# A change to a kernel

A Trainium2 kernel in Tile for eight cores. Each change is traced through the code before it is run; then its result is given, and at the end why.

## The inputs

From the reference program:

~~~python
D_MODEL = 1024
BATCH = 1
SEQ = 256
DEPTH = 2
CHUNK = 64
N_MIXERS = 2
N_HEADS = 16
HEAD_DIM = D_MODEL // N_HEADS
IDX_HEADS = 8
IDX_DIM = 64
TOPK_MAX = 256
Q_BLOCK = 128
ATTN_SPLITS = (D_MODEL, 2 * D_MODEL, 3 * D_MODEL,
               3 * D_MODEL + IDX_HEADS * IDX_DIM,
               3 * D_MODEL + IDX_HEADS * IDX_DIM + IDX_DIM)
ATTN_PROJ = 3 * D_MODEL + IDX_HEADS * IDX_DIM + IDX_DIM + IDX_HEADS
SSM_WIDTH = D_MODEL
SSM_GROUP = 16
SSM_GROUPS = SSM_WIDTH // SSM_GROUP
SSM_STATE = 64
SSM_GROUP_BLOCK = 16
D_FF = 2816
CONV_WIDTH = 3
EPS = 1e-6
kernel_name = 'hybrid_dsa_s5_convffn_adaln'
_drawn_inputs = setup_float32
def setup_float32(seed: int = 0) -> dict:
    key = jax.random.key(0)
    ks = jax.random.split(key, 24)
    f32 = jnp.float32
    n_attn = (DEPTH + 1) // 2
    n_ssm = DEPTH // 2
    G, P, GS = SSM_GROUPS, SSM_STATE, SSM_GROUP
    def nrm(k, shape, std):
        return std * jax.random.normal(k, shape, f32)
    lam_im_base = math.pi * jnp.arange(P, dtype=f32)
    return {
        'x': nrm(ks[0], (BATCH, SEQ, D_MODEL), 1.0),
        'c': nrm(ks[1], (BATCH, D_MODEL), 1.0),
        'mod_w': nrm(ks[2], (DEPTH, D_MODEL, 6 * D_MODEL), 0.5 * D_MODEL ** -0.5),
        'mod_b': nrm(ks[3], (DEPTH, 6 * D_MODEL), 0.02),
        'norm_mix_g': 1.0 + nrm(ks[4], (DEPTH, D_MODEL), 0.02),
        'norm_ffn_g': 1.0 + nrm(ks[5], (DEPTH, D_MODEL), 0.02),
        'attn_w_in': nrm(ks[6], (n_attn, D_MODEL, ATTN_PROJ), D_MODEL ** -0.5),
        'attn_w_out': nrm(ks[7], (n_attn, D_MODEL, D_MODEL), D_MODEL ** -0.5),
        'ssm_w_in': nrm(ks[8], (n_ssm, D_MODEL, SSM_WIDTH), D_MODEL ** -0.5),
        'ssm_lam_re': -0.5 + nrm(ks[9], (n_ssm, G, P), 0.01),
        'ssm_lam_im': lam_im_base + nrm(ks[10], (n_ssm, G, P), 0.01),
        'ssm_log_dt': jax.random.uniform(ks[11], (n_ssm, G), f32,
                                         minval=math.log(1e-3), maxval=math.log(1e-1)),
        'ssm_b_re': nrm(ks[12], (n_ssm, G, P, GS), (2.0 * GS) ** -0.5),
        'ssm_b_im': nrm(ks[13], (n_ssm, G, P, GS), (2.0 * GS) ** -0.5),
        'ssm_c_re': nrm(ks[14], (n_ssm, G, GS, P), 0.5),
        'ssm_c_im': nrm(ks[15], (n_ssm, G, GS, P), 0.5),
        'ssm_d': nrm(ks[16], (n_ssm, G, GS), 1.0),
        'ssm_w_glu': nrm(ks[17], (n_ssm, SSM_WIDTH, 2 * D_MODEL), SSM_WIDTH ** -0.5),
        'ffn_w_up': nrm(ks[18], (DEPTH, D_MODEL, 2 * D_FF), D_MODEL ** -0.5),
        'ffn_conv_w': nrm(ks[19], (DEPTH, CONV_WIDTH, 2 * D_FF), CONV_WIDTH ** -0.5),
        'ffn_conv_b': nrm(ks[20], (DEPTH, 2 * D_FF), 0.02),
        'ffn_w_down': nrm(ks[21], (DEPTH, D_FF, D_MODEL), D_FF ** -0.5),
        'final_g': 1.0 + nrm(ks[22], (D_MODEL,), 0.02),
    }
def setup_float32(seed=0):
    import zlib
    import numpy as np
    out = dict(_drawn_inputs(seed))
    spreads = {}
    factors = {'norm_mix_g': 2.717,
     'norm_ffn_g': 6.643,
     'ssm_lam_re': 200.0,
     'ffn_conv_b': 7.192,
     'final_g': 24.568,
     'ssm_lam_im': 64.0,
     'ssm_log_dt': 64.0,
     'ssm_b_re': 64.0,
     'ssm_b_im': 64.0,
     'ssm_c_re': 64.0,
     'ssm_c_im': 64.0}
    for name, (base, spread) in spreads.items():
        noise = np.random.default_rng([zlib.crc32(name.encode()), seed]).standard_normal(out[name].shape)
        drawn = base * np.exp(spread * noise) if base else spread * noise
        out[name] = __import__('jax').numpy.asarray(drawn.astype(out[name].dtype))
    for name, factor in factors.items():
        out[name] = (out[name] * factor).astype(out[name].dtype)
    return out
def setup_inputs():
    return {k: jnp.asarray(v).astype(jnp.bfloat16) for k, v in setup_float32(0).items()}
~~~

## The kernel

This version passes the check below. Parts that the changes do not touch are left out, as marked.

~~~python
import numpy as np
import ml_dtypes
from concourse import mybir, bass
BF = mybir.dt.bfloat16
F16 = mybir.dt.float16
F32 = mybir.dt.float32
ACT = mybir.ActivationFunctionType
ALU = mybir.AluOpType
AX = mybir.AxisListType
G8 = [list(range(8))]
ALLAX = ("core_a", "core_b", "hbm")
NEG = -1.0e30
EPS = 1e-6
LCH = 4
NCH = 64
def input_shard_spec():
    return {
        "c": (None, ALLAX),
        "mod_w": (None, ALLAX, None),
        "ssm_w_in": (None, None, ALLAX),
        "ssm_lam_re": (None, ALLAX, None),
        "ssm_lam_im": (None, ALLAX, None),
# ... lines 23 to 30 left out
def _ap(t, off, dims):
    b = t[:]
    return bass.AP(b.tensor, b.offset + off, [list(b.ap[0])] + [list(d) for d in dims])
def kernel(tc, ins, outs):
    nc = tc.nc
    out = outs[0]
    V, S, T, P = nc.vector, nc.scalar, nc.tensor, nc.gpsimd
    SYNC = mybir.DependencyInfo(mybir.DependencyClass.Sync, mybir.DependencyReason.DATA)
# ... lines 39 to 65 left out
    NF = f32c.shape[1]
# ... lines 67 to 77 left out
    with es:
        es.enter_context(nc.allow_non_contiguous_dma(reason="small parameter loads"))
        es.enter_context(tc.manual_schedule(engines={mybir.EngineType.Activation, mybir.EngineType.SP, mybir.EngineType.PE, mybir.EngineType.DVE}))
        wp = es.enter_context(tc.sbuf_pool(name="wp", bufs=1))
        ps = es.enter_context(tc.psum_pool(name="ps", bufs=3))
        p2 = es.enter_context(tc.psum_pool(name="p2", bufs=2))
        pp = es.enter_context(tc.psum_pool(name="pp", bufs=1))
        wk = es.enter_context(tc.sbuf_pool(name="wk", bufs=2))
        cnt = [0]
        def bank(dt=F32, pool=None):
            cnt[0] += 1
            n = 512 if dt == F32 else 1024
            return (pool or ps).tile([128, n], dt, name=f"bk{cnt[0]}", tag="bank")
        def banks2():
            cnt[0] += 1
            return p2.tile([128, 2, 512], F32, name=f"bb{cnt[0]}", tag="bank2")
        def sb(shape, dt, name, tag=None):
            return wp.tile(shape, dt, name=name, **({"tag": tag} if tag else {}))
        def after(a, b):
            tc.add_manual_dep(a.ins, b.ins.name, SYNC)
        paced = []
        def load(out, in_, pace=True):
            d = nc.sync.dma_start(out=out, in_=in_)
            if pace:
                if len(paced) >= 2:
                    after(d, paced[-2])
                paced.append(d)
            return d
        def exchange(*moves):
            with tc.collective(replica_groups=G8, shared_outs=[m[1] for m in moves], sems=len(moves)) as cc:
                incs = []
                for (kind, o, i, pat), sem in zip(moves, cc.sems):
                    incs.append(cc.remote_dma_broadcast_einops(o, i, remote_sem=sem, **{kind: pat}))
                for (kind, o, i, pat), sem, inc in zip(moves, cc.sems, incs):
                    cc.wait_inc(sem, inc, acquire=[o])
        AG = "R p f -> S p R f"
        A2A = "R P S F -> S P R F"
        jobs = []
        def pump(n):
            while n and jobs:
                try:
                    next(jobs[0])
                    n -= 1
                except StopIteration:
                    jobs.pop(0)
        def drain(j):
            if j in jobs:
                jobs.remove(j)
            for _ in j:
                pass
        wsrc = sb([128, 512], BF, "wsrc")
        V.memset(wsrc[:], 0.0)
        def warm(n):
            b = bank(pool=pp)
            for _ in range(n):
                T.matmul(b[:], wsrc[:, 0:128], wsrc[:], start=True, stop=True)
        cT = sb([128, 1], BF, "cT")
        nc.sync.dma_start(out=cT[:], in_=ins["c"].rearrange("a p -> p a"))
# ... lines 136 to 142 left out
        ce = sb([128, 1], F32, "ce")
        S.activation(ce[:], cT[:], ACT.Exp, scale=-1.0)
        xr = sb([128, 2, 1024], BF, "xr", "wout")
        nc.scalar.dma_start(out=xr[:], in_=ins["x"][0].rearrange("(a p) f -> p a f", p=128))
        id16 = sb([128, 128], F16, "id16")
        nc.scalar.dma_start(out=id16[:], in_=c_i16[:, :])
        for i in range(2):
# ... lines 150 to 159 left out
        lrow = sb([8, 4, 64], BF, "lrow")
        wqkv = sb([128, 3, 8, 128], BF, "wqkv", "wdn1")
        idb = bfk[:, 0:128]
        repb = bfk[0:32, 128:256]
# ... lines 164 to 181 left out
        V.memset(cwT[:].rearrange("p a b -> p (a b)"), 0.0)
        qz = sb([128, 8, 128], F16, "qz")
        V.memset(qz[:].rearrange("p a b -> p (a b)"), 0.0)
        cond = sb([128, 1], F32, "cond")
        V.tensor_scalar(ce[:], ce[:], 1.0, None, op0=ALU.add)
        V.reciprocal(cond[:], ce[:])
        V.tensor_tensor(cond[:], cond[:], cT[:], op=ALU.mult)
        c2 = sb([128, 2], F16, "c2")
        V.tensor_copy(c2[:, 0:1], cond[:])
        V.tensor_tensor(c2[:, 1:2], cond[:], c2[:, 0:1], op=ALU.subtract)
# ... lines 192 to 196 left out
        mv = lambda l, i: modT[:, 48 * l + 8 * i:48 * l + 8 * i + 8]
        def mod_mm(l, t0, t1, pool=None):
            n = t1 - t0
            pm = bank(pool=pool)
            pv = pm[:, 0:2 * n].rearrange("p (t two) -> p t two", two=2)
            for t in range(n):
                T.matmul(pv[:, t, :], mw[l][:, (t0 + t) * 128:(t0 + t + 1) * 128], c2[:], start=True, stop=True)
            return pv
        def mod_red(sp, pv):
            return V.tensor_reduce(sp[:], pv, axis=AX.X, op=ALU.add)
        def mod_reduce(ev, n, l0):
            red = wk.tile([128, 96], F32, name=f"red{l0}", tag="red")
            V.tensor_reduce(red[:, 0:n], ev[:].rearrange("p r n -> p n r"), axis=AX.X, op=ALU.add)
            V.tensor_tensor(modT[:, l0:l0 + n], red[:, 0:n], rowsT[:, l0:l0 + n], op=ALU.add)
        xT = sb([128, 8, 32], F32, "xT")
        xt_ = bank(BF)
        for k in range(8):
            T.transpose(xt_[:, 32 * k:32 * k + 32], xo[:, k * 128:(k + 1) * 128], idb[0:32, 0:32])
        V.tensor_copy(xT[:].rearrange("p k t -> p (k t)"), xt_[:, 0:256])
        sp0 = sb([128, 16], F32, "sp0")
        g0 = mod_red(sp0, mod_mm(0, 0, 16, pp))
        for i in range(3):
            l_ = nc.sync.dma_start(out=widx[:, 2 + 2 * i:4 + 2 * i], in_=awin[:, 2 + 2 * i:4 + 2 * i, 3072:3656])
            if i == 0:
                after(l_, g0)
        for i in (1,):
            load(wqkv[:, i], awin[:, :, bass.ds(pid * 128 + 1024 * i, 128)])
        nc.sync.dma_start(out=f32k[:], in_=c_f32[:, :])
        admt = sb([32, 256], F32, "admt")
        nc.sync.dma_start(out=admt[:], in_=c_adm[bass.ds(pid, 1), :, :].rearrange("a p f -> (a p) f"))
        nc.sync.dma_start(out=rows[16:32, 1, :], in_=ins["norm_ffn_g"].rearrange("l (k p) -> (l k) p", p=128))
        nc.sync.dma_start(out=rows[32:40, 1, :], in_=ins["final_g"].rearrange("(k p) -> k p", p=128))
        nc.sync.dma_start(out=ldt[:], in_=ins["ssm_log_dt"][0].partition_broadcast(128))
        for i in range(2):
# ... lines 231 to 238 left out
        def bct(a, n=8):
            return a.unsqueeze(2).to_broadcast([128, n, 32])
        def bck(a, n=8):
            return a.unsqueeze(1).to_broadcast([128, n, 32])
        def rstd_of(x, tag, precise=False, mid=None):
            sq = wk.tile([128, 8, 32], F32 if precise else BF, name=f"sq{tag}", tag="xa" if precise else "sq")
            S.activation(sq[:], x[:], ACT.Square)
            b = bank()
            if precise:
                s1 = wk.tile([128, 32], F32, name=f"s1{tag}", tag="ln")
                V.tensor_reduce(s1[:], sq[:].rearrange("p k t -> p t k"), axis=AX.X, op=ALU.add)
                T.matmul(b[:, 0:32], onesf[:], s1[:], start=True, stop=True)
            else:
                for k in range(8):
                    T.matmul(b[:, 0:32], onesb, sq[:, k, :], start=(k == 0), stop=(k == 7))
            ln = wk.tile([128, 32], F32, name=f"ln{tag}", tag="ln")
            r = wk.tile([128, 32], F32, name=f"rs{tag}", tag="rs")
            if mid:
                mid()
            S.activation(ln[:], b[:, 0:32], ACT.Ln, bias=epst[:])
            S.activation(r[:], ln[:], ACT.Exp, scale=-0.5)
            return r
        ssq = [sb([128, 1], F32, f"ssq{a}") for a in range(2)]
        jk = [sb([128, 1024], BF, f"jk{a}", f"rv{a}") for a in range(2)]
        def square(a):
            S.activation(jk[a][:], xr[:, a], ACT.Square, accum_out=ssq[a][:])
        r0 = rstd_of(xT, "a0", precise=True, mid=lambda: square(0))
        square(1)
        xn = sb([128, 8, 32], F32, "xn")
        V.tensor_tensor(xn[:], xT[:], bck(r0[:]), op=ALU.mult)
        rt = bank(BF)
        T.transpose(rt[:, 0:96], rows[0:96, 0, :], idb[0:96, 0:96])
        T.transpose(rt[:, 96:112], rows[0:16, 1, :], idb[0:16, 0:16])
        V.tensor_copy(rowsT[:, 0:112], rt[:, 0:112])
        xnp = [banks2() for a in range(2)]
        rdg = [sb([128, 128], F16, f"rdg{a}") for a in range(2)]
        for a in range(2):
            S.activation(ssq[a][:], ssq[a][:], ACT.Ln, bias=epst[:], scale=1.0 / 1024)
            S.activation(ssq[a][:], ssq[a][:], ACT.Exp, scale=-0.5)
        def rdiag(a):
            V.tensor_scalar(rdg[a][:], id16[:], ssq[a][:], None, op0=ALU.mult)
        xnv = lambda k: xnp[k // 4][:, (k // 2) % 2, 256 * (k % 2):256 * (k % 2) + 256]
        NP_ = LCH + 1
        MAGIC = 12582912.0
        I2PI = float(np.float32(1.0 / (2 * np.pi)))
        TWOPI = 6.2831845
        lam = sb([128, 2, 8], F32, "lam")
# ... lines 286 to 301 left out
        BD = sb([128, LCH, 8, 16], BF, "BD")
        def frac(dst, src, n):
            V.tensor_scalar(n, src, MAGIC, MAGIC, op0=ALU.add, op1=ALU.subtract)
            V.tensor_tensor(dst, src, n, op=ALU.subtract)
        def trig():
            lt = bank(BF, pp)
            T.transpose(lt[:, 0:8], lrow[:].rearrange("g a p -> g (a p)")[:, 0:128], idb[0:8, 0:8])
            T.transpose(lt[:, 8:16], lrow[:].rearrange("g a p -> g (a p)")[:, 128:256], idb[0:8, 0:8])
            S.activation(dtt[:], ldt[:], ACT.Exp)
            V.tensor_copy(lam[:].rearrange("p a g -> p (a g)"), lt[:, 0:16])
            yield
# ... lines 313 to 316 left out
            V.tensor_tensor(mag[:], rho[:].unsqueeze(2).to_broadcast([128, 8, NP_]),
                            jrow[:, 0:NP_].unsqueeze(1).to_broadcast([128, 8, NP_]), op=ALU.mult)
            S.activation(mag[:], mag[:], ACT.Exp)
            yield
            nn = sb([128, 8], F32, "nn")
# ... lines 322 to 352 left out
        def b16(a):
            return a.unsqueeze(2).to_broadcast([128, 8, 16])
        def pairs(x):
            return x.rearrange("p (q b) c -> p q b c", b=2)
        bb = sb([128, 2, 8, 16], F32, "bb")
        Wf = sb([128, NP_, 8, 16], BF, "Wf")
        def ssm_prep():
# ... lines 360 to 415 left out
            MT = sb([128, LCH, 8, 16], BF, "MT")
# ... lines 417 to 430 left out
            bv = b[:, 0:512].rearrange("p (k c) -> p k c", k=LCH)
            S.copy(Mt_[:, :, 0:128], bv)
            S.copy(Mt_[:, :, 128:192], bv[:, :, 0:64])
            for b_ in range(2):
                S.activation(Mz[:, b_], Mt_[:], ACT.Copy, scale=pmask[:, b_:b_ + 1])
            w1 = sb([128, NP_, 8, 16], F32, "w1")
            w2 = sb([128, NP_, 8, 16], F32, "w2")
            def ozd(a, t):
                return _ap(Oz, (a * 8 * LCH + t) * 32, [[2 * LCH * 32, 4], [LCH * 32 + 16, 2], [1, 16]])
            for k in range(NP_):
# ... lines 441 to 445 left out
                if k:
                    S.copy(ozd(0, k - 1), pairs(Wf[:, k]))
                yield
            for k in range(1, NP_):
# ... lines 450 to 454 left out
                yield
            jobs.append(lags())
            yield
        def lags():
            V.tensor_copy(_ap(bz, 0, [[64, 4], [48, 2], [1, 16]]), pairs(bb[:, 0]))
            yield
            pkk = bank(pool=pp)
            for g in range(8):
                q = 32 * (g // 2)
# ... lines 464 to 479 left out
        j_cang = turns(psi, NCH, [c[:] for c in cang])
        jobs.append(j_trig)
        mod_reduce(ev0, 16, 0)
        m0 = sb([128, 8], F32, "m0")
        V.scalar_tensor_tensor(m0[:], mv(0, 1), 1.0, gmix(0), op0=ALU.add, op1=ALU.mult)
# ... lines 485 to 487 left out
        V.tensor_tensor(h32[:], h32[:], bct(mv(0, 0)), op=ALU.add)
        hown = sb([128, 2, 8, 32], F16, "hown")
        rdiag(1)
        V.tensor_copy(hown[:, 0], h32[:])
        ho_ = V.tensor_tensor(hown[:, 1], h32[:], hown[:, 0], op=ALU.subtract)
        for k in range(8):
            for a in range(2):
                T.matmul(xnv(k)[:, 128 * a:128 * a + 128], xr[:, a, 128 * k:128 * k + 128], rdg[a][:], start=True, stop=True)
        hall0 = sb([128, 8, 256], F16, "hall0", "hall0")
        def hmod(k):
            S.activation(hall0[:, k], xnv(k), ACT.Identity, bias=modT[:, k:k + 1], scale=m0[:, k:k + 1])
        for k in range(4):
            hmod(k)
# ... lines 501 to 504 left out
        for k in range(8):
            for a in range(2):
                T.matmul(pkv[64 * a:64 * a + 64], widx[:, k, 512:576], hown[:, :, k, :], start=(k == 0), stop=(k == 7), skip_group_check=True)
        for m in range(4):
            for k in range(8):
# ... lines 510 to 516 left out
        qik = sb([128, 4, 32], F32, "qik")
        kiv = sb([128, 32], F32, "kiv")
        kall = sb([128, 256], F32, "kall", "t1a")
        V.tensor_copy(tlo[:, 4, :], pkv[:, 1, :])
        kv_ = V.tensor_tensor(kiv[:], pkv[:, 0, :], tlo[:, 4, :], op=ALU.add)
        exchange(("repeat", kall[:].rearrange("p (r t) -> p r t", r=8), kiv[:], AG))
        for k in range(4, 8):
            hmod(k)
        V.tensor_copy(tlo[:, 0:4, :], piv[:, 0:4, 1, :])
        V.tensor_tensor(qik[:], piv[:, 0:4, 0, :], tlo[:, 0:4, :], op=ALU.add)
        rt2 = bank(BF, pp)
        T.transpose(rt2[:, 0:40], rows[0:40, 1, :], idb[0:40, 0:40])
        wi = sb([32, 8], F32, "wi")
        S.copy(wi[:], pw[0:32, 16:24])
        T.matmul(pw[:, 0:8], selT, wi[:], start=True, stop=True)
        V.tensor_copy(rowsT[:, 112:136], rt2[:, 16:40])
        wtmp = sb([128, 2, 8], F32, "wtmp")
        V.tensor_tensor(wtmp[:], pw[:, 0:8].unsqueeze(1).to_broadcast([128, 2, 8]), hmask, op=ALU.mult)
        wsel = sb([128, 2], F32, "wsel")
        V.tensor_reduce(wsel[:], wtmp[:], axis=AX.X, op=ALU.add)
        selw = sb([128, 2, 32], F32, "selw")
        for a in range(2):
            V.tensor_scalar(selw[:, a, :], selm, wsel[:, a:a + 1], None, op0=ALU.mult)
        l_ = load(wqkv[:, 2], awin[:, :, bass.ds(pid * 128 + 2048, 128)])
        after(l_, ho_)
        load(wqkv[:, 0], awin[:, :, bass.ds(pid * 128, 128)])
        crow = sb([16, 352], BF, "crow")
        crw = sb([128, 4, 64], BF, "crw")
        cre = ins["ssm_c_re"][0].rearrange("g c p -> (g c) p")
        cim = ins["ssm_c_im"][0].rearrange("g c p -> (g c) p")
        dcol = sb([128, 1], BF, "dcol")
        distt = sb([64, 256], F16, "distt")
        diagt = sb([64, 4, 128], F16, "diagt")
        wout = sb([128, 8, 1024], BF, "wout", "wout")
        wo_ = ins["attn_w_out"][0].rearrange("(k p) c -> p k c", p=128)
        wup = [sb([128, 2, 8, 352], BF, f"wup{l}") for l in range(2)]
        wdn = [sb([128, 3, 1024], BF, f"wdn{l}", f"wdn{l}") for l in range(2)]
        def load_up(l):
            uw = ins["ffn_w_up"][l].rearrange("(k p) c -> p k c", p=128)
            for kh in range(2):
                for h in (1, 0):
                    small(2)
                    load(wup[l][:, h, 4 * kh:4 * kh + 4, :], uw[:, 4 * kh:4 * kh + 4, bass.ds(pid * 352 + 2816 * h, 352)])
        def load_dn(l, gate):
            a = load(wdn[l][:, 0:2, :], ins["ffn_w_down"][l, 0:256, :].rearrange("(k p) c -> p k c", p=128))
            if gate is not None:
                after(a, gate)
            load(wdn[l][0:96, 2, :], ins["ffn_w_down"][l, 256:352, :])
        wssm = sb([128, 8, 128], BF, "wssm")
        smalls = [(distt[32 * i:32 * i + 32, :], c_dist[bass.ds(pid * 32, 32), :]) for i in range(2)]
        smalls.append((diagt[:], c_diag[:, :, :]))
        for h in range(2):
            smalls.append((crow[6 * h:6 * h + 6, :], ins["ffn_conv_w"].rearrange("l j c -> (l j) c")[:, bass.ds(pid * 352 + 2816 * h, 352)]))
            smalls.append((crow[12 + 2 * h:14 + 2 * h, :], ins["ffn_conv_b"][:, bass.ds(pid * 352 + 2816 * h, 352)]))
        smalls += [(bA[0:64], bre), (bA[64:128], bim), (bB[0:64], bim), (bB[64:128], bre)]
        smalls += [(crw[:, i, :], src) for i, src in enumerate((cre, cim, cim, cre))]
        smalls.append((dcol[:], ins["ssm_d"][0].rearrange("g c -> (g c)").unsqueeze(1)))
        def small(n=1):
            for _ in range(n):
                if smalls:
                    o, i = smalls.pop(0)
                    nc.sync.dma_start(out=o, in_=i)
        for i in range(2):
            load(mw[0][:, 2048 + 2048 * i:4096 + 2048 * i], ins["mod_w"][0][:, 2048 + 2048 * i:4096 + 2048 * i])
            small(2)
        for i in range(4):
            load(wout[:, 2 * i:2 * i + 2], wo_[:, 2 * i:2 * i + 2])
            small(1)
        load_up(0)
        for i in range(3):
            load(mw[1][:, 2048 * i:2048 * i + 2048], ins["mod_w"][1][:, 2048 * i:2048 * i + 2048])
        load_dn(0, None)
        load(wssm[:], ins["ssm_w_in"][0].rearrange("(k p) c -> p k c", p=128))
        pump(6)
        rl = sb([128, 2, 256], F32, "rl", "t2c")
        pl = [bank(), bank(pool=pp)]
        for a in range(2):
            T.matmul(pl[a][:, 0:256], qik[64 * a:64 * a + 64], kall[64 * a:64 * a + 64, :], start=True, stop=True)
        S.activation(rl[:, 0, :], pl[0][:, 0:256], ACT.Relu)
        V.tensor_scalar(rl[:, 1, :], pl[1][:, 0:256], 0.0, None, op0=ALU.max)
        kvs = sb([128, 3, 256], F16, "kvs")
        vT = sb([128, 256], F16, "vT")
        pk = bank()
        psc = banks2()[:, 0]
        for k in range(8):
            if k == 4:
                for a in range(2):
                    T.matmul(psc[0:32, 0:256], selw[:, a, :], rl[:, a, :], start=(a == 0), stop=(a == 1))
            T.matmul(pk[:, 0:256], wqkv[:, 1, k, :], hall0[:, k], start=(k == 0), stop=(k == 7))
        work = sb([32, 256], F32, "work")
        V.tensor_tensor(work[:], psc[0:32, 0:256], admt[:], op=ALU.add)
        S.copy(kvs[:, 0], pk[:, 0:256])
        pv_ = bank()
        for k in range(8):
            T.matmul(pv_[:, 0:256], wqkv[:, 2, k, :], hall0[:, k], start=(k == 0), stop=(k == 7))
        S.copy(vT[:], pv_[:, 0:256])
        pq = bank()
        for k in range(8):
            T.matmul(pq[:, 0:256], wqkv[:, 0, k, :], hall0[:, k], start=(k == 0), stop=(k == 7))
        pvt = bank(F16)
        for kt in range(2):
            T.transpose(pvt[:, 128 * kt:128 * kt + 128], vT[:, 128 * kt:128 * kt + 128], id16[:])
        vg = S.copy(kvs[:, 1], pvt[:, 0:256])
        S.activation(kvs[:, 2], pq[:, 0:256], ACT.Copy, scale=0.125)
        sp1 = sb([128, 32], F32, "sp1")
        ev1 = sb([128, 8, 32], F32, "ev1")
        pvb = mod_mm(0, 16, 48)
        kall_ = sb([128, 8, 256], F16, "kall_", "kall_")
        vall = sb([128, 8, 256], F16, "vall", "vall")
        qall = sb([128, 8, 32], F16, "qall")
        exchange(("repeat", kall_[:], kvs[:, 0], AG),
                 ("repeat", vall[:], kvs[:, 1], AG),
                 ("rearrange", qall[:], kvs[:, 2].rearrange("p (r t) -> p r t", r=8), A2A),
                 )
        NT = (128, 128, 96)
        cws = sb([128, 3, 2, 2], F32, "cws")
        def conv_rows():
            ct_ = bank(BF, pp)
            for i, n in enumerate(NT):
                T.transpose(ct_[0:n, 16 * i:16 * i + 16], crow[:, 128 * i:128 * i + n], idb[0:16, 0:16])
            V.tensor_copy(cwT[:, 0:2, :].rearrange("p a b -> p (a b)"), ct_[:, 0:32])
            yield
            V.tensor_copy(cwT[0:96, 2, :], ct_[0:96, 32:48])
            yield
            V.tensor_reduce(cws[:], cwT[:, :, 0:12].rearrange("p i (h l j) -> p i h l j", h=2, l=2), axis=AX.X, op=ALU.add)
            yield
        class Prep:
            def __init__(self, l):
                self.l = l
                self.dgs = sb([128, 3, 2, 3, 128], BF, f"dgs{l}", "dgs")
                self.zs = [[sb([128, 258], BF, f"zs{l}{i}{half}", f"zs{i}{half}") for half in range(2)] for i in range(3)]
                self.bias = sb([128, 3, 2], F32, f"fb{l}")
                self.shb = sb([128, 8], BF, f"shbf{l}")
                self.m = sb([128, 8], F32, f"mscf{l}")
            def taps(self):
                l = self.l
                for i, n in enumerate(NT):
                    for half in (1, 0):
                        for j in range(3):
                            c_ = cwT[0:n, i, 6 * half + 3 * l + j:6 * half + 3 * l + j + 1]
                            S.activation(self.dgs[0:n, i, half, j, 0:n], idb[0:n, 0:n], ACT.Copy, scale=c_)
                            yield
            def shift(self):
                l = self.l
                V.tensor_copy(self.shb[:], mv(l, 3))
                yield
                pbz = bank(pool=pp)
                for i, n in enumerate(NT):
                    for half in range(2):
                        c = 2 * i + half
                        for k in range(8):
                            T.matmul(pbz[0:n, c:c + 1], wup[l][:, half, k, 128 * i:128 * i + n], self.shb[:, k:k + 1], start=(k == 0), stop=(k == 7))
                for i, n in enumerate(NT):
                    pz2 = pbz[0:n, 2 * i:2 * i + 2]
                    for half in range(2):
                        V.tensor_scalar(self.zs[i][half][0:n, 0:2], pbz[0:n, 2 * i + half:2 * i + half + 1].to_broadcast([n, 2]), -1.0, None, op0=ALU.mult)
                        yield
                    V.tensor_tensor(self.bias[0:n, i, :], pz2, cws[0:n, i, :, l], op=ALU.mult)
                    yield
                for i, n in enumerate(NT):
                    V.tensor_tensor(self.bias[0:n, i, :], self.bias[0:n, i, :], cwT[0:n, i, 12 + l:16:2], op=ALU.add)
                    yield
            def scale(self):
                V.scalar_tensor_tensor(self.m[:], mv(self.l, 4), 1.0, gffn(self.l), op0=ALU.add, op1=ALU.mult)
        prep0 = Prep(0)
        j_taps = prep0.taps()
        j_conv = conv_rows()
        jobs.append(j_conv)
        j_ssm = ssm_prep()
        m8 = sb([32, 8], F32, "m8")
        qzv = qz[:].rearrange("p (a b) c -> p a b c", b=2)
        qav = qall[:].rearrange("p (a b) t -> p a b t", b=2)
        pS = [banks2()[:, 0], banks2()[:, 0], bank(), bank(pool=pp)]
        sv = [pS[t][:, 0:256] for t in range(4)]
        for r in range(8):
            V.max(out=m8[:], in_=work[:])
            pump(1)
            V.match_replace(out=work[:], in_to_replace=m8[:], in_values=work[:], imm_value=-3.0e38)
            if r < 7:
                pump(1)
            if r == 3:
                mod_red(sp1, pvb)
                exchange(("repeat", ev1[:], sp1[:], AG))
            if r == 6:
                for b in range(2):
                    for a in range(2):
                        c0 = 32 * (2 * b + a)
                        S.copy(qzv[64 * a:64 * a + 64, :, b, c0:c0 + 32], qav[64 * a:64 * a + 64, :, b, :])
                for t in range(4):
                    T.matmul(sv[t], diagt[:, t, :], distt[:], start=True, stop=False, skip_group_check=True)
                    for j in range(2):
                        T.matmul(sv[t], qz[:, 2 * t + j, :], kall_[:, 2 * t + j, :], start=False, stop=False, skip_group_check=True)
        mb = sb([32, 256], BF, "mb")
        V.tensor_scalar(mb[:], work[:], -2.0e38, NEG, op0=ALU.is_gt, op1=ALU.mult)
        nmx = [sb([128, 1], F32, f"nmx{t}") for t in range(4)]
        sums = [sb([128, 1], F32, f"sums{t}") for t in range(4)]
        rs4 = [sb([128, 1], F32, f"rs4{t}") for t in range(4)]
        pr = [sb([128, 256], F16, f"pr{t}") for t in range(4)]
        dg = [sb([128, 128], F16, f"dg{t}") for t in range(4)]
        pT = [sb([128, 2, 128], F16, f"pT{t}") for t in range(4)]
        osb = [sb([128, 2, 32], F16, f"osb{t}") for t in range(4)]
        for t in range(4):
            T.matmul(sv[t], repb, mb[:], start=False, stop=True, skip_group_check=True)
        po = bank()
        py = None
        def top(t):
            V.tensor_reduce(nmx[t][:], sv[t], axis=AX.X, op=ALU.max, negate=True)
            S.activation(pr[t][:], sv[t], ACT.Exp, bias=nmx[t][:], accum_out=sums[t][:])
        def soft(t):
            V.reciprocal(rs4[t][:], sums[t][:])
            V.tensor_scalar(dg[t][:], id16[:], rs4[t][:], None, op0=ALU.mult)
        def flip(t):
            pt = bank(pool=ps)
            for kt in range(2):
                T.matmul(pt[:, 128 * kt:128 * kt + 128], pr[t][:, 128 * kt:128 * kt + 128], dg[t][:], start=True, stop=True)
            (S.copy if t % 2 else V.tensor_copy)(pT[t][:].rearrange("p a c -> p (a c)"), pt[:, 0:256])
        def pvalue(t):
            for h in range(4):
                pr_, a = 2 * t + h // 2, h % 2
                for kt in range(2):
                    T.matmul(po[64 * a:64 * a + 64, 32 * pr_:32 * pr_ + 32],
                             vall[:, pr_, 128 * kt + 64 * a:128 * kt + 64 * a + 64],
                             pT[t][:, kt, 32 * h:32 * h + 32], start=(kt == 0), stop=(kt == 1))
            (V.tensor_copy if t % 2 else S.copy)(osb[t][:].rearrange("p a t -> p (a t)"), po[:, 64 * t:64 * t + 64])
        def proj(t):
            nonlocal py
            if py is None:
                py = bank(pool=pp)
            for k in (2 * t, 2 * t + 1):
                for m in range(8):
                    T.matmul(py[:, 32 * m:32 * m + 32], wout[:, k, 128 * m:128 * m + 128], osb[k // 2][:, k % 2, :],
                             start=(k == 0 and m == 0), stop=(k == 7 and m == 7), skip_group_check=True)
        for t in range(7):
            if t == 0:
                top(0)
            if t < 3:
                top(t + 1)
            if t < 4:
                soft(t)
            if t == 0:
                mod_reduce(ev1, 32, 16)
                prep0.scale()
            if 1 <= t < 5:
                flip(t - 1)
            if 2 <= t < 6:
                pvalue(t - 2)
            if t >= 3:
                proj(t - 3)
        def residual(x, y, gate, tag):
            t = wk.tile([128, 8, 32], F32, name=f"rt{tag}", tag="rest")
            V.tensor_tensor(t[:], y, bct(gate), op=ALU.mult)
            xn = sb([128, 8, 32], F32, f"x{tag}")
            V.tensor_tensor(xn[:], t[:], x[:], op=ALU.add)
            return xn
        drain(j_trig)
        drain(j_conv)
        jobs.append(j_cang)
        jobs.append(j_ssm)
        x1 = residual(xT, py[:, 0:256].rearrange("p (m t) -> p m t", m=8), mv(0, 2), "r1")
        def norm_exchange(x, m, tag, extra=(), mid=None):
            xm = sb([128, 8, 32], BF, f"xm{tag}", "xm")
            g = V.tensor_tensor(xm[:], x[:], bct(m[:]), op=ALU.mult)
            r = rstd_of(x, tag)
            if mid:
                mid(g)
            hall = sb([128, 8, 256], BF, f"hall{tag}", {"f0": "vall", "s": "hall0", "f1": "kall_"}[tag])
            rall = sb([128, 8, 32], F32, f"rall{tag}", "rall")
            exchange(("repeat", hall[:], xm[:].rearrange("p k t -> p (k t)"), AG), ("repeat", rall[:], r[:], AG), *extra)
            return hall[:].rearrange("p r (k t) -> p r k t", k=8), rall[:].rearrange("p r t -> p (r t)")
        def ffn(x, l, prep, gate2, tag, mid=None, before=None, late=None):
            hv, ra = norm_exchange(x, prep.m, f"f{tag}", (), mid)
            S.preload_act_table_set("silu_and_others")
            before()
            acts = sb([128, 3, 256], BF, f"act{tag}", "acts")
            pd = [banks2() for _ in range(2)]
            pdv = lambda m_: pd[m_ // 4][:, (m_ // 2) % 2, 256 * (m_ % 2):256 * (m_ % 2) + 256]
            def up(i, half):
                n = NT[i]
                pz = bank()
                for k in range(8):
                    T.matmul(pz[0:n, 0:256], wup[l][:, half, k, 128 * i:128 * i + n], hv[:, :, k, :], start=(k == 0), stop=(k == 7))
                V.tensor_tensor(prep.zs[i][half][0:n, 2:258], pz[0:n, 0:256], ra[0:n], op=ALU.mult)
                pump(4)
            def conv(i, half):
                n = NT[i]
                pc = bank()
                for j in range(3):
                    T.matmul(pc[0:n, 0:256], prep.dgs[0:n, i, half, j, 0:n], prep.zs[i][half][0:n, j:j + 256], start=(j == 0), stop=(j == 2))
                return pc
            def glu(i, pcs):
                n = NT[i]
                sg = wk.tile([128, 256], F32, name=f"sg{tag}{i}", tag="sg")
                S.activation(sg[0:n], pcs[0][0:n, 0:256], ACT.Silu, bias=prep.bias[0:n, i, 1:2])
                V.scalar_tensor_tensor(acts[0:n, i, :], pcs[1][0:n, 0:256], prep.bias[0:n, i, 0:1], sg[0:n], op0=ALU.add, op1=ALU.mult)
            def down(i):
                n = NT[i]
                for m_ in range(8):
                    T.matmul(pdv(m_), wdn[l][0:n, i, 128 * m_:128 * m_ + 128], acts[0:n, i, :],
                             start=(i == 0 and m_ % 2 == 0), stop=(i == 2), skip_group_check=True)
            for i in range(3):
                up(i, 1)
# ... lines 818 to 830 left out
            for m_ in range(4):
                S.activation(sd[1][:, :, m_, :], pdv(4 + m_).rearrange("p (r t) -> p r t", r=8), ACT.Copy, scale=gate2[:, 4 + m_:5 + m_])
                V.tensor_scalar(sd[0][:, :, m_, :], pdv(m_).rearrange("p (r t) -> p r t", r=8), gate2[:, m_:m_ + 1], None, op0=ALU.mult)
            exchange(*[("rearrange", rv[h][:].rearrange("p r m t -> p r (m t)"), sd[h][:].rearrange("p r m t -> p r (m t)"), A2A) for h in range(2)])
            return rv
        def gather_sum(rv, x, tag):
            xn = sb([128, 8, 32], F32, f"xr{tag}")
            for h in range(2):
                pa = bank()
                for r in range(8):
                    T.matmul(pa[:, 0:128], idb, rv[h][:, r].rearrange("p m t -> p (m t)"), start=(r == 0), stop=(r == 7))
                V.tensor_tensor(xn[:, 4 * h:4 * h + 4, :], pa[:, 0:128].rearrange("p (m t) -> p m t", m=4), x[:, 4 * h:4 * h + 4, :], op=ALU.add)
            return xn
        ev2 = sb([128, 8, 48], F32, "ev2")
        sp2 = sb([128, 48], F32, "sp2")
        wglu = []
        wgl = ins["ssm_w_glu"][0].rearrange("(k p) c -> p k c", p=128)
        def mid0(g):
            pass
        def before0():
            S.activation(csp[:], csp[:], ACT.Sin, scale=TWOPI)
            for _ in range(18):
                next(j_taps)
            drain(prep0.shift())
            mod_red(sp2, mod_mm(1, 0, 48, pp))
            exchange(("repeat", ev2[:], sp2[:], AG))
            pump(12)
        def late0():
            for _ in range(18):
                pump(1)
            drain(j_cang)
            S.activation(css[:, 0, :], cang[0][:], ACT.Sin, scale=TWOPI)
            S.activation(css[:, 1, :], cang[1][:], ACT.Sin, scale=TWOPI)
            S.copy(ssin[0:64], css[0:64, 1, :])
            S.activation(ssin[64:128], css[64:128, 1, :], ACT.Copy, scale=-1.0)
            S.copy(rL[:], mag[:, :, LCH:LCH + 1].to_broadcast([128, 8, NCH]))
            for h in range(2):
                wglu.append(sb([128, 8, 1024], BF, f"wglu{h}", f"big{h}"))
                for i in range(4):
                    load(wglu[h][:, 2 * i:2 * i + 2], wgl[:, 2 * i:2 * i + 2, 1024 * h:1024 * h + 1024])
            load_up(1)
            load_dn(1, None)
        rv0 = ffn(x1, 0, prep0, mv(0, 5), "0", mid=mid0, before=before0, late=late0)
        prep1 = Prep(1)
        mss = sb([128, 8], F32, "mss")
        gh = sb([128, 8], F32, "gh")
        shs = sb([128, 8], BF, "shs")
        bu = sb([128, 1], F32, "bu")
        pump(12)
        mod_reduce(ev2, 48, 48)
        V.scalar_tensor_tensor(mss[:], mv(1, 1), 1.0, gmix(1), op0=ALU.add, op1=ALU.mult)
        V.tensor_copy(shs[:], mv(1, 0))
# ... lines 883 to 889 left out
        V.tensor_copy(bu[:], pbu[:, 0:1])
        prep1.scale()
        while jobs:
            pump(1)
        drain(prep1.taps())
        usb = sb([128, LCH, NCH], BF, "usb")
        gcs = sb([128, 2, 8, NCH], BF, "gcs")
# ... lines 897 to 905 left out
        def state_in(hf):
            px = banks2()
            for b in range(2):
                for a in range(2):
                    for gg in range(2):
                        g = 4 * hf + 2 * b + gg
                        q = 32 * (g // 2)
                        for s_ in range(LCH):
                            T.matmul(px[:, b, 128 * a + 64 * gg:128 * a + 64 * gg + 64], Mz[q:q + 32, gg, LCH - 1 - s_, 64 * a:64 * a + 128], usb[q:q + 32, s_, :],
                                     start=(s_ == 0), stop=(s_ == LCH - 1))
            return px
        def scan(hf, px):
            cl = slice(256 * hf, 256 * hf + 256)
            xa = wk.tile([128, 256], BF, name=f"xa{hf}", tag="xab")
            xb = wk.tile([128, 256], BF, name=f"xb{hf}", tag="xbb")
            gs = wk.tile([128, 256], BF, name=f"gs{hf}", tag="gs")
            v2 = lambda x: x.rearrange("p (b f) -> p b f", b=2)
            V.tensor_tensor(v2(xa[:]), px[:, :, 0:128], v2(cosT[:, cl]), op=ALU.mult)
            V.tensor_tensor(v2(xb[:]), px[:, :, 128:256], v2(ssin[:, cl]), op=ALU.mult)
            V.tensor_tensor(xa[:], xa[:], xb[:], op=ALU.add)
            V.tensor_tensor_scan(gs[:], rL[:].rearrange("p g j -> p (g j)")[:, cl], xa[:], 0.0, op0=ALU.mult, op1=ALU.add)
            V.tensor_tensor(gcs[:, 0, 4 * hf:4 * hf + 4].rearrange("p g j -> p (g j)"), gs[:], cosT[:, cl], op=ALU.mult)
            V.tensor_tensor(gcs[:, 1, 4 * hf:4 * hf + 4].rearrange("p g j -> p (g j)"), gs[:], sinT[:, cl], op=ALU.mult)
        px0 = state_in(0)
        px1 = state_in(1)
        for k in range(LCH):
            T.matmul(pyv[:, k:LCH, :], BD[:, k].rearrange("p g c -> p (g c)"), usb[:, 0:LCH - k, :], start=(k == 0), stop=False, skip_group_check=True)
        scan(0, px0)
        scan(1, px1)
        for hf in range(2):
            for a in range(2):
                for g in range(4 * hf, 4 * hf + 4):
                    q = 32 * (g // 2)
                    for t in range(LCH):
                        T.matmul(pyv[q:q + 32, t, 1:NCH], Oz[:, a, g, t, :], gcs[:, a, g, 0:NCH - 1], start=False,
                                 stop=(hf == 1 and a == 1 and g == 7 and t == LCH - 1), skip_group_check=True)
        S.activation(ysb[:].rearrange("p d (j s) -> p s (d j)", s=LCH), pyv, ACT.Gelu_apprx_tanh)
        yall = sb([128, 8, 32], BF, "yall")
        exchange(("rearrange", yall[:], ysb[:], A2A))
        x3 = sb([128, 8, 32], F32, "x3")
        for hf in range(2):
# ... lines 947 to 952 left out
            tg = wk.tile([128, 4, 32], F32, name=f"tg{hf}", tag="tg")
            ms = slice(4 * hf, 4 * hf + 4)
            S.activation(tg[:], pg[:, 128:256].rearrange("p (m t) -> p m t", m=4), ACT.Tanh, scale=0.5)
            V.scalar_tensor_tensor(tg[:], tg[:], 1.0, pg[:, 0:128].rearrange("p (m t) -> p m t", m=4), op0=ALU.add, op1=ALU.mult)
            V.tensor_tensor(tg[:], tg[:], bct(gh[:, ms], 4), op=ALU.mult)
            V.tensor_tensor(x3[:, ms], tg[:], x2[:, ms], op=ALU.add)
        S.preload_act_table_set("natural_log_exp_and_others")
        def before1():
            drain(prep1.shift())
            warm(2)
# ... lines 963 to 966 left out
        sq = wk.tile([128, 8, 32], BF, name="sqfin", tag="sq")
# ... lines 968 to 985 left out
~~~

## The check

Each version is built for the chip and then run in the instruction-level simulator with its race detector on. The run must end, and the outputs must be finite and agree with the reference within bounds. A version can fail by a data race, a semaphore race, a deadlock, NaN or inf, wrong values, a read of memory that it has not written, or a refusal by the build. The simulator fills memory that was never written with NaN and refuses most reads of bytes that still belong to an earlier tile. Tile gives a tile its slot at its first write; tiles of one tag take their slots in the order in which the code first writes them, while other ready work may be reordered; a deadlock over slots is found when the kernel is built. The race detector takes semaphore waits and drains, with what follows from them, as order. Queue order serves between TensorE's matmuls and transposes, except in the row-tile case below; on another engine it does not order a compute instruction's write after an earlier compute instruction's read, whatever the distance. It also counts as data races, when nothing orders them, two engines on one PSUM bank and 32-partition quadrant, reads included; two matmuls from different row tiles of one tiling mode into one bank and quadrant; and two Pool instructions in which different Q7 cores both read or both write the same 16 partitions, the cores being counted from each operand's start partition. A wait on an engine's compute instruction covers its earlier compute instructions. Most reads of SBUF or PSUM bytes last written under another tensor's name are refused, padding included.

## Change 1, to the kernel above

~~~diff
--- before.py
+++ after.py
@@ -215,6 +215,7 @@
         V.tensor_copy(xT[:].rearrange("p k t -> p (k t)"), xt_[:, 0:256])
         sp0 = sb([128, 16], F32, "sp0")
         g0 = mod_red(sp0, mod_mm(0, 0, 16, pp))
+        warm(2)
         for i in range(3):
             l_ = nc.sync.dma_start(out=widx[:, 2 + 2 * i:4 + 2 * i], in_=awin[:, 2 + 2 * i:4 + 2 * i, 3072:3656])
             if i == 0:
@@ -270,6 +271,7 @@
         T.transpose(rt[:, 0:96], rows[0:96, 0, :], idb[0:96, 0:96])
         T.transpose(rt[:, 96:112], rows[0:16, 1, :], idb[0:16, 0:16])
         V.tensor_copy(rowsT[:, 0:112], rt[:, 0:112])
+        warm(6)
         xnp = [banks2() for a in range(2)]
         rdg = [sb([128, 128], F16, f"rdg{a}") for a in range(2)]
         for a in range(2):
@@ -526,9 +528,14 @@
         V.tensor_tensor(qik[:], piv[:, 0:4, 0, :], tlo[:, 0:4, :], op=ALU.add)
         rt2 = bank(BF, pp)
         T.transpose(rt2[:, 0:40], rows[0:40, 1, :], idb[0:40, 0:40])
+        kvs = sb([128, 3, 256], F16, "kvs")
+        pk = bank()
+        for k in range(8):
+            T.matmul(pk[:, 0:256], wqkv[:, 1, k, :], hall0[:, k], start=(k == 0), stop=(k == 7))
         wi = sb([32, 8], F32, "wi")
         S.copy(wi[:], pw[0:32, 16:24])
         T.matmul(pw[:, 0:8], selT, wi[:], start=True, stop=True)
+        S.copy(kvs[:, 0], pk[:, 0:256])
         V.tensor_copy(rowsT[:, 112:136], rt2[:, 16:40])
         wtmp = sb([128, 2, 8], F32, "wtmp")
         V.tensor_tensor(wtmp[:], pw[:, 0:8].unsqueeze(1).to_broadcast([128, 2, 8]), hmask, op=ALU.mult)
@@ -583,9 +590,10 @@
             load(wout[:, 2 * i:2 * i + 2], wo_[:, 2 * i:2 * i + 2])
             small(1)
         load_up(0)
+        small(20)
+        load_dn(0, None)
         for i in range(3):
             load(mw[1][:, 2048 * i:2048 * i + 2048], ins["mod_w"][1][:, 2048 * i:2048 * i + 2048])
-        load_dn(0, None)
         load(wssm[:], ins["ssm_w_in"][0].rearrange("(k p) c -> p k c", p=128))
         pump(6)
         rl = sb([128, 2, 256], F32, "rl", "t2c")
@@ -594,21 +602,16 @@
             T.matmul(pl[a][:, 0:256], qik[64 * a:64 * a + 64], kall[64 * a:64 * a + 64, :], start=True, stop=True)
         S.activation(rl[:, 0, :], pl[0][:, 0:256], ACT.Relu)
         V.tensor_scalar(rl[:, 1, :], pl[1][:, 0:256], 0.0, None, op0=ALU.max)
-        kvs = sb([128, 3, 256], F16, "kvs")
         vT = sb([128, 256], F16, "vT")
-        pk = bank()
         psc = banks2()[:, 0]
+        pv_ = bank()
         for k in range(8):
             if k == 4:
                 for a in range(2):
                     T.matmul(psc[0:32, 0:256], selw[:, a, :], rl[:, a, :], start=(a == 0), stop=(a == 1))
-            T.matmul(pk[:, 0:256], wqkv[:, 1, k, :], hall0[:, k], start=(k == 0), stop=(k == 7))
+            T.matmul(pv_[:, 0:256], wqkv[:, 2, k, :], hall0[:, k], start=(k == 0), stop=(k == 7))
         work = sb([32, 256], F32, "work")
         V.tensor_tensor(work[:], psc[0:32, 0:256], admt[:], op=ALU.add)
-        S.copy(kvs[:, 0], pk[:, 0:256])
-        pv_ = bank()
-        for k in range(8):
-            T.matmul(pv_[:, 0:256], wqkv[:, 2, k, :], hall0[:, k], start=(k == 0), stop=(k == 7))
         S.copy(vT[:], pv_[:, 0:256])
         pq = bank()
         for k in range(8):
@@ -681,13 +684,12 @@
         prep0 = Prep(0)
         j_taps = prep0.taps()
         j_conv = conv_rows()
-        jobs.append(j_conv)
         j_ssm = ssm_prep()
         m8 = sb([32, 8], F32, "m8")
         qzv = qz[:].rearrange("p (a b) c -> p a b c", b=2)
         qav = qall[:].rearrange("p (a b) t -> p a b t", b=2)
-        pS = [banks2()[:, 0], banks2()[:, 0], bank(), bank(pool=pp)]
-        sv = [pS[t][:, 0:256] for t in range(4)]
+        pS = [banks2() for _ in range(2)]
+        sv = [pS[t // 2][:, t % 2, 0:256] for t in range(4)]
         for r in range(8):
             V.max(out=m8[:], in_=work[:])
             pump(1)
@@ -707,8 +709,9 @@
                     for j in range(2):
                         T.matmul(sv[t], qz[:, 2 * t + j, :], kall_[:, 2 * t + j, :], start=False, stop=False, skip_group_check=True)
         mb = sb([32, 256], BF, "mb")
+        warm(6)
         V.tensor_scalar(mb[:], work[:], -2.0e38, NEG, op0=ALU.is_gt, op1=ALU.mult)
-        nmx = [sb([128, 1], F32, f"nmx{t}") for t in range(4)]
+        nmx = [sb([128, 2], F32, f"nmx{t}") for t in range(2)]
         sums = [sb([128, 1], F32, f"sums{t}") for t in range(4)]
         rs4 = [sb([128, 1], F32, f"rs4{t}") for t in range(4)]
         pr = [sb([128, 256], F16, f"pr{t}") for t in range(4)]
@@ -720,8 +723,7 @@
         po = bank()
         py = None
         def top(t):
-            V.tensor_reduce(nmx[t][:], sv[t], axis=AX.X, op=ALU.max, negate=True)
-            S.activation(pr[t][:], sv[t], ACT.Exp, bias=nmx[t][:], accum_out=sums[t][:])
+            S.activation(pr[t][:], sv[t], ACT.Exp, bias=nmx[t // 2][:, t % 2:t % 2 + 1], accum_out=sums[t][:])
         def soft(t):
             V.reciprocal(rs4[t][:], sums[t][:])
             V.tensor_scalar(dg[t][:], id16[:], rs4[t][:], None, op0=ALU.mult)
@@ -729,7 +731,7 @@
             pt = bank(pool=ps)
             for kt in range(2):
                 T.matmul(pt[:, 128 * kt:128 * kt + 128], pr[t][:, 128 * kt:128 * kt + 128], dg[t][:], start=True, stop=True)
-            (S.copy if t % 2 else V.tensor_copy)(pT[t][:].rearrange("p a c -> p (a c)"), pt[:, 0:256])
+            (S.copy if t == 3 else V.tensor_copy)(pT[t][:].rearrange("p a c -> p (a c)"), pt[:, 0:256])
         def pvalue(t):
             for h in range(4):
                 pr_, a = 2 * t + h // 2, h % 2
@@ -746,22 +748,28 @@
                 for m in range(8):
                     T.matmul(py[:, 32 * m:32 * m + 32], wout[:, k, 128 * m:128 * m + 128], osb[k // 2][:, k % 2, :],
                              start=(k == 0 and m == 0), stop=(k == 7 and m == 7), skip_group_check=True)
-        for t in range(7):
-            if t == 0:
-                top(0)
-            if t < 3:
-                top(t + 1)
-            if t < 4:
-                soft(t)
-            if t == 0:
-                mod_reduce(ev1, 32, 16)
-                prep0.scale()
-            if 1 <= t < 5:
-                flip(t - 1)
-            if 2 <= t < 6:
-                pvalue(t - 2)
-            if t >= 3:
-                proj(t - 3)
+        for b in range(2):
+            V.tensor_reduce(nmx[b][:], pS[b][:, :, 0:256], axis=AX.X, op=ALU.max, negate=True)
+        for t in range(4):
+            top(t)
+        soft(0)
+        flip(0)
+        soft(1)
+        flip(1)
+        pvalue(0)
+        soft(2)
+        flip(2)
+        pvalue(1)
+        proj(0)
+        soft(3)
+        flip(3)
+        pvalue(2)
+        proj(1)
+        pvalue(3)
+        proj(2)
+        proj(3)
+        mod_reduce(ev1, 32, 16)
+        prep0.scale()
         def residual(x, y, gate, tag):
             t = wk.tile([128, 8, 32], F32, name=f"rt{tag}", tag="rest")
             V.tensor_tensor(t[:], y, bct(gate), op=ALU.mult)
@@ -796,7 +804,7 @@
                 for k in range(8):
                     T.matmul(pz[0:n, 0:256], wup[l][:, half, k, 128 * i:128 * i + n], hv[:, :, k, :], start=(k == 0), stop=(k == 7))
                 V.tensor_tensor(prep.zs[i][half][0:n, 2:258], pz[0:n, 0:256], ra[0:n], op=ALU.mult)
-                pump(4)
+                pump(3)
             def conv(i, half):
                 n = NT[i]
                 pc = bank()
@@ -852,12 +860,11 @@
             for _ in range(18):
                 next(j_taps)
             drain(prep0.shift())
+            warm(4)
+            pump(12)
+        def late0():
             mod_red(sp2, mod_mm(1, 0, 48, pp))
             exchange(("repeat", ev2[:], sp2[:], AG))
-            pump(12)
-        def late0():
-            for _ in range(18):
-                pump(1)
             drain(j_cang)
             S.activation(css[:, 0, :], cang[0][:], ACT.Sin, scale=TWOPI)
             S.activation(css[:, 1, :], cang[1][:], ACT.Sin, scale=TWOPI)
~~~

### Trace

1. The hunks, in order.
   - a: `warm(2)` after `g0`: one `pp` bank, PE only.
   - b: `warm(6)` after the `rowsT[:, 0:112]` copy: one `pp` bank.
   - c: the `pk` matmuls and `kvs[:, 0]` copy move up, beside `rt2` and `pw`; `ps` bank.
   - d: `small(20)` and `load_dn(0, None)` go before the `mw[1]` loads.
   - e: `pv_` takes the loop that interleaves with `psc`; the old `pk` lines go.
   - f: `jobs.append(j_conv)` removed; `pS` becomes two `banks2()` tiles, and `pp` no longer holds scores.
   - g: `warm(6)` before `mb`; `nmx` becomes two [128, 2] tiles.
   - h: `top` loses its reduce; `flip` changes copy engine; the attention loop is unrolled; `mod_reduce(ev1, 32, 16)` and `prep0.scale()` move behind `proj(3)`.
   - i: `pump(4)` becomes `pump(3)`; `before0` gets `warm(4)` and loses `mod_red(sp2, ...)` and its exchange to `late0`; `late0` loses 18 pumps.

2. Hunks a and b. Is a `pp` slot free for each `warm`? `pp` has `bufs=1`. For a, `mod_mm(0, 0, 16, pp)` is read by `g0`, written before the warm matmuls, so PE waits for DVE's reduce and goes on. The warm bank has no reader, so its last matmul ends its life. `wsrc` is memset by DVE under its own name at the start. For b, `rt` is a `ps` bank and is not involved. Unseen lines lie between a and b; no printed `pp` tile is live across b.

3. Hunk c. Who writes the operands of the moved `pk`? `wqkv[:, 1]` comes from the `for i in (1,)` load, well earlier. `hall0[:, k]` comes from `hmod(0..3)` and then `hmod(4..7)`, both printed before the new place. Slots: `pkv` is last read by `kv_` and `piv` by the `qik` add, both earlier than `pk`'s first write; `pw` stays live. Even if all three sat in `ps`, at most `pw` is still held, leaving room. On ACT the order is `wi` copy, then the `kvs[:, 0]` copy; on PE, `pk`, then the `selT` matmul that needs `wi`. No cycle: the `wi` copy needs only older `pw` data. The `kvs` copy is PSUM fp32 to SBUF fp16 on ScalarE, legal.

4. Hunk d. The `smalls` list has 2 + 1 + 4 + 4 + 4 + 1 = 16 entries. Pops before `small(20)`: 2·2 = 4, then 4·1 = 4, then `load_up(0)` with 4·2 = 8, total 16. So `small(20)` does nothing. `load_dn(0, None)` writes `wdn0`, whose only printed user of that tag is `wdn[0]`; pacing only links each load to the one two places back, so reordering makes no backward edge.

5. Hunk e. `pv_` and `psc` are separate banks, `wqkv[:, 2]` is loaded before, and `vT` is copied after all eight matmuls. `ps` holds at most `pl[0]`, `pv_`, `pq`, each released by a reader earlier than the next need. Nothing found.

6. Hunk f, the scores. `p2` has two slots: `psc` is read by the `work` add before `sv` is written at r = 6. `sv[0]`, `sv[1]` are banks 0 and 1 of `pS[0]`; `sv[2]`, `sv[3]` those of `pS[1]`. Does one `start=True` wipe another's sum? The Trainium skill's PSUM page confines the clear to the 2 KiB bank; each `sv` has its own. Closed.

7. Hunks g and h, the numbers. `pS[b][:, :, 0:256]` is [128, 2, 256], reduced along X to [128, 2], one PSUM input on VectorE. `top(t)` reads column `t % 2` of `nmx[t // 2]`: t = 0 gives tile 0 column 0, t = 3 tile 1 column 1. Both reduces precede the exps. DVE on `pS[1]` beside ACT on `pS[0]` touches different banks. `po` plus two `pt` fill `ps`; `flip(2)` needs `flip(0)`'s tile, whose copy comes before it in the text. `mod_reduce(ev1, ...)` still precedes `mv(0, 2)` in `x1`.

8. Hunk f again: when does `conv_rows` now run? `j_conv = conv_rows()` only makes a generator. With the append gone, no `pump` reaches it. Its first trip is `drain(j_conv)`, which the diff leaves in place, after `proj(3)` and before
   `x1 = residual(xT, py[:, 0:256]..., mv(0, 2), "r1")`.
   Its first lines are `ct_ = bank(BF, pp)`, three `T.transpose(ct_...)`, then `V.tensor_copy(cwT[:, 0:2, :]..., ct_[:, 0:32])`.

9. Which tile holds the single `pp` slot then? `proj(0)` makes `py = bank(pool=pp)` and writes it; `proj(3)` ends its accumulation. Its only reader is `V.tensor_tensor(t[:], y, bct(gate), op=ALU.mult)` inside `residual`, later than `drain(j_conv)`. Both tiles carry tag `bank` in a pool with `bufs=1`, and `py` was written first. So the `ct_` transpose must wait until the residual multiply has read `py`.

10. Does that multiply run without `ct_`? It is a DVE instruction, and `tc.manual_schedule` lists both PE and DVE, so DVE keeps the written order: the copies from `ct_` to `cwT`, the `cws` reduce, then the multiply. The copy waits for the transpose, the transpose for `py`'s release, the release for the multiply, the multiply stands behind the copy. That is a cycle over the `pp` slot. It depends on no timing.

11. Could the earlier version have had the same cycle? There `j_conv` stood in `jobs` behind `j_trig`, with 6 pumps plus 15 in the top-k loop, 21 in all. `trig`'s yields are partly left out, but a conversion started in those pumps writes `ct_` and reads it before `py` exists, so the late `drain` finds it finished. The removed append is what moves the first write behind `py`. `drain(j_trig)` is harmless here: its `lt` is taken before its first yield, long since pumped.

12. Hunk i. `prep0.shift()` takes `pbz` in `pp` and reads it inside one drain; `warm(4)` follows. `mod_mm(1, 0, 48, pp)` in `late0` could meet a `pp` tile held by a half-pumped job, such as `pkk` in `lags`; `lags` and the place where `late` is called are left out, so nothing is concluded. `ev2` is still exchanged before `mod_reduce(ev2, 48, 48)`.

13. Weighing. The banks, indices, loads and new operands of hunks a to e, g and h close. The one certain fault is in steps 8 to 10: `ct_` needs the slot of `py` while `py`'s reader is queued on DVE behind `ct_`'s reader. The possible clash in `late0` is later and unseen. The forecast is that scheduling finds no way to give `ct_` a slot and the build stops with a deadlock. The residual doubt is whether the manual order binds DVE as strictly as its name says.

Verdict before the run: it deadlocks (chance of passing: 12 in 100).

### Result

The version deadlocked.

~~~text
concourse.bass_interp.DeadlockException: Deadlock detected!
Tile wglu1_1150 (needed by I-1151, InstDMACopy from kernel.py::100) is waiting for a slot of tag 'big1' of pool 'wp' (bufs=1); all of that tag's slots are held by mw1_116.
Tile bk31_798 (needed by I-799, InstMatmult from kernel.py::639) is waiting for a slot of tag 'bank' of pool 'pp' (bufs=1); all of that tag's slots are held by bk29_705.
If the tiles on a line above must be live at the same time, raise bufs= for their tag or give some of them another tag.
Core 0, ins I-800, InstMatmult from kernel.py::639 deadlocked waiting for instruction I-799, InstMatmult from kernel.py::639 to start in instruction I-800
Core 0, ins I-801, InstMatmult from kernel.py::639 deadlocked waiting for instruction I-800, InstMatmult from kernel.py::639 to start in instruction I-801
Core 0, ins I-802, InstTensorCopy from kernel.py::640 deadlocked waiting for instruction I-801, InstMatmult from kernel.py::639 to complete in instruction I-802
Core 0, ins I-802, InstTensorCopy from kernel.py::640 deadlocked waiting for instruction I-800, InstMatmult from kernel.py::639 to complete in instruction I-802
Core 0, ins I-803, InstTensorCopy from kernel.py::642 deadlocked waiting for instruction I-801, InstMatmult from kernel.py::639 to complete in instruction I-803
Core 0, ins I-803, InstTensorCopy from kernel.py::642 deadlocked waiting for instruction I-800, InstMatmult from kernel.py::639 to complete in instruction I-803
Core 0, ins I-803, InstTensorCopy from kernel.py::642 deadlocked waiting for instruction I-802, InstTensorCopy from /op
~~~

## Trying a fix

Steps 8 to 10 found this fault. Tile bk31_798 is ct_, whose transposes start at I-799, and bk29_705 is py; flip(3)'s bank is number 30 between them. The wglu1 line follows, as mw1's last printed reader is queued later.

~~~diff
--- before.py
+++ after.py
@@ -635,5 +635,5 @@
         cws = sb([128, 3, 2, 2], F32, "cws")
         def conv_rows():
-            ct_ = bank(BF, pp)
+            ct_ = bank(BF)
             for i, n in enumerate(NT):
                 T.transpose(ct_[0:n, 16 * i:16 * i + 16], crow[:, 128 * i:128 * i + n], idb[0:16, 0:16])
~~~

At drain(j_conv) the three ps slots can hold only po and the flip tiles, and all their readers stand earlier in the text. ct_ therefore gets a slot without the residual multiply, while py keeps the pp slot. Both pools pad to one bank, so PSUM use stays equal. The remaining risk is the hidden one of step 12: mod_mm(1, 0, 48, pp) in late0 may meet a pp tile of a half-pumped job. Chance of passing: 77 in 100.

The patched version passed the check.

The run confirms that the cycle is gone and that `mod_mm(1, 0, 48, pp)` in `late0` still runs; the patched version was not run on a chip. The forecast's "can hold only `po` and the flip tiles" guesses at the left-out lines of `trig`. The patch cures the fault and keeps the whole change, but `ct_` now takes a `ps` slot. `drain(j_conv)` placed behind `x1` would also break the cycle.

## Why change 1 failed

A tile gets its slot at its first write, and a `bufs=1` slot is free only after its holder's last use; that use must not wait, by engine order or by data, for work that needs the slot. The slot at the first write comes from the text under "The check", the cycle from the code and the messages. In the original kernel the append let pumps reach the conversion; that version passes, so its `ct_` was first written before `py`.

On a chip. The build stops while the instructions are being ordered, so no program exists and nothing reaches a chip.

The trace in hindsight. The forecast was right, and steps 8 to 10 decided it. Step 5's "`ps` holds at most `pl[0]`, `pv_`, `pq`" leaves out `pvt` and `pvb`, which come from `ps` as well; `pvb` lives until r = 3, and the step's conclusion stands. Step 4's 16 entries and step 11's 21 printed pumps recount correctly. Step 11's claim that the pumps finished the conversion rests on left-out yields of `trig`, and step 3's place for `pw` on left-out lines. The result settles step 13's doubt over DVE's order. The patched version passes with `mod_mm(1, 0, 48, pp)` still in `late0`, which settles step 12's doubt.

To carry over. When a generator leaves the job list and only a later `drain` runs it, list its tiles in `bufs=1` pools and check that no such slot is held there by a tile of which a later use waits, by engine order or by data, for the drained work.
